# A change to a kernel

A Trainium2 kernel in raw Bass. Each change is traced through the code before it is run; then its result is given, and at the end why.

## The inputs

From the reference program:

~~~python
D_MODEL = 1024
BATCH = 1
SEQ = 1024
DEPTH = 1
DEC_BATCH = 8
DEC_SEQ = 4
PAST_LEN = 2048
PAGE_SIZE = 128
D_MIX = D_MODEL
D_A = D_MIX // 2
N_BLK_A = 8
BLK_W_A = D_A // N_BLK_A
CONV_W = 4
RG_C = 8.0
D_B = D_MIX - D_A
HEAD_DIM = 64
N_HEADS_B = D_B // HEAD_DIM
DILATED_CFG = ((128, 1), (512, 4), (2048, 16))
WIN_MAX = max(w for w, _ in DILATED_CFG)
Q_BLK = 128
ROPE_THETA = 10000.0
N_GROUPS = 4
N_EXP_PER_GROUP = 4
N_EXPERTS = N_GROUPS * N_EXP_PER_GROUP
TOP_K_INNER = 2
D_EXPERT = 512
DN_ALPHA = (2.0 * DEPTH) ** 0.25
DN_BETA = (8.0 * DEPTH) ** -0.25
LN_EPS = 1e-5
NEG_INF = -1e30
kernel_name = "hymba_rglru_dilated_hmoe_step"
F32 = jnp.float32
~~~

The reference program's inputs, by name, type and shape:

~~~text
x_prompt: float32 [1, 1024, 1024]
x_sample: float32 [8, 4, 1024]
state_conv: float32 [8, 3, 512]
state_rglru: float32 [8, 512]
cache_win_k: float32 [8, 2048, 8, 64]
cache_win_v: float32 [8, 2048, 8, 64]
c_prompt: float32 [1, 1024]
c_sample: float32 [8, 1024]
w_ada: float32 [1024, 6144]
b_ada: float32 [6144]
w_in: float32 [1024, 2560]
conv_w: float32 [4, 512]
conv_b: float32 [512]
w_rg_a: float32 [8, 64, 64]
b_rg_a: float32 [8, 64]
w_rg_x: float32 [8, 64, 64]
b_rg_x: float32 [8, 64]
rg_lambda: float32 [512]
g_norm_a: float32 [512]
g_norm_b: float32 [512]
w_out: float32 [1024, 1024]
ln1_g: float32 [1024]
ln1_b: float32 [1024]
w_router_group: float32 [1024, 4]
b_router_group: float32 [4]
w_router_expert: float32 [4, 1024, 4]
b_router_expert: float32 [4, 4]
w_exp_gate: float32 [16, 1024, 512]
w_exp_up: float32 [16, 1024, 512]
w_exp_down: float32 [16, 512, 1024]
ln2_g: float32 [1024]
ln2_b: float32 [1024]
~~~

## The kernel

This version passes the check below. Parts that the changes do not touch are left out, as marked.

~~~python
import math
from contextlib import ExitStack
import numpy as np
import concourse.bass as bass
from concourse import mybir
F32 = mybir.dt.float32
F32R = mybir.dt.float32r
I32 = mybir.dt.int32
ALU = mybir.AluOpType
ACT = mybir.ActivationFunctionType
X = mybir.AxisListType.X
P = 128
D = 1024
KD = D // P
SEQ = 1024
NT = SEQ // P
# ... lines 17 to 19 left out
TOK = SEQ + NS
DA = 512
CT = DA // P
DB = 512
H = 8
HD = 64
PAIRS = H // 2
PAST = 2048
NMOD = 6
NSEQ = 1 + B
# ... lines 30 to 46 left out
ROUTE_PARTS = (("valid", TOK // P + 1), ("before", P), ("restart", NE * (TOK // P + 1)), ("steps", NT),
# ... lines 48 to 51 left out
SKEYS = NEAR + TS * FARM + NS
def aligned(offset):
    return (offset + 31) // 32 * 32
def ds(a, n):
    return bass.ds(a, n)
class Sem:
    def __init__(self, sem, unit=1, credit=0):
        self.sem, self.unit, self.credit = sem, unit, credit
    def at(self, events):
        value = (events + self.credit) * self.unit
        assert not isinstance(value, int) or value > 0, "no wait is needed here"
        return value
# ... lines 64 to 82 left out
def block_semaphores(nc, ctx):
    taken = []
    def new(name):
        taken.append(nc.alloc_semaphore(name))
# ... lines 87 to 92 left out
def program(nc, a, out, dram):
    ctx = ExitStack()
    with ctx:
        def alloc(c):
            return lambda name, shape, dt=F32: c.enter_context(nc.sbuf_tensor(name, shape, dt))
        sb = alloc(ctx)
        ident = sb("ident", [P, P])
        cols = sb("cols", [P, 40])
        silu = sb("silu", [P, KD, NSEQ])
        s_ring0 = [Sem(nc.alloc_semaphore(f"ring{j}"), 16) for j in range(10)]
        s_wo = [Sem(nc.alloc_semaphore(f"wo{j}"), 16) for j in range(4)]
# ... lines 104 to 109 stand in the diff
        with ExitStack() as late:
            sbl = alloc(late)
            at_a = aligned(nc.sbuf_base)
            gelu_in = sbl("gelu_in", [P, CT, TOK])
            ssq = sbl("ssq", [P, NT + 1, CT])
            with ExitStack() as c2:
                sb2 = alloc(c2)
                at_q = aligned(nc.sbuf_base)
                qT = sb2("qT", [P, PAIRS, TOK])
# ... lines 119 to 125 stand in the diff
                ybT = sb2("ybT", [P, PAIRS, TOK])
                at_r = aligned(nc.sbuf_base)
                ring0 = {"at": at_r, "slots": sb2("ring0", [P, 4, 4, DB]),
# ... lines 129 to 135 stand in the diff
                mixing(nc, a, out, dram, ident, cols, gelu_in, ybT, ssq, logits, at_v, split, ring0, s_wo, s_rows, s_fill)
        with ExitStack() as c4:
            sb4 = alloc(c4)
            route = {
                "w": sb4("w12", [P, 2, NT + 1]),
# ... lines 141 to 149 left out
            with ExitStack() as c5:
                sb5 = alloc(c5)
                new_sem = block_semaphores(nc, c5)
                ew = {
                    "gu": sb5("e_wgu", [P, 2, KD, FE]),
                    "down": sb5("e_wd", [P, KF, D]),
                    "s_gate": Sem(new_sem("e_wgate"), 16),
                    "s_up": Sem(new_sem("e_wup"), 16),
                    "s_d": Sem(new_sem("e_wdn"), 16),
                }
                raw = [aligned(nc.sbuf_base) - 4 * KD * FE * i for i in (3, 2, 1)]
                late_x = [nc.alloc_sbuf_tensor_at(f"x1_late{t}", [P, D], F32, offset=raw[t // 4] + 4 * D * (t % 4)) for t in range(NT + 1)]
                late_dg = nc.alloc_sbuf_tensor_at("w_diagonal", [P, 2, NT + 1, P], F32, offset=raw[2] + 4 * D)
# ... lines 163 to 169 stand in the diff
    PIECE = 4 * P * KD
    NSR = B * (CONVW - 1) + B
    NTAIL = B * TS + (CONVW - 1) + 1 + B
    TAIL_S, TAIL_P, TAIL_HP, TAIL_HS = 0, NS, NS + 3, NS + 4
    NTT = NT + 1
    COPIES = (2, 3, 4, 5, 7, 8, 10, 11)
    LAST = 4
    HALF = MW // 2
# ... lines 178 to 180 left out
    BLOCKS = ["X0", "G0", "X1", "G1", "X2", "G2", "X3", "G3"]
    SECTIONS = (2, 1, 0)
    NPIECE = len(BLOCKS) + 4 * len(SECTIONS)
    event = {name: e for e, name in enumerate(EVENTS)}
    with ExitStack() as ctx:
        new_sem = block_semaphores(nc, ctx)
        sb = lambda n, s, dt=F32: ctx.enter_context(nc.sbuf_tensor(n, s, dt))
        ps = lambda n, s: ctx.enter_context(nc.psum_tensor(n, s, F32))
        place = lambda n, s, offset: nc.alloc_sbuf_tensor_at(n, s, F32, offset=offset)
        S = lambda n, unit=1: Sem(new_sem(n), unit)
        at_u = aligned(nc.sbuf_base)
# ... lines 192 to 197 stand in the diff
        at_wa = aligned(nc.sbuf_base)
        wa = sb("wa", [P, CT, P])
        wx = sb("wx", [P, CT, P])
        strow = sb("st_rows", [NTAIL, DA])
        xs = sb("xs", [P, CT, B, CONVW - 1 + TS])
# ... lines 203 to 206 left out
        modS = sb("modS", [P, 2, KD, NSEQ])
        cos = sb("n_cos", [P, NTT, HD // 2])
        sin = sb("n_sin", [P, NTT, HD])
        rot = sb("n_rot", [P, ROT, DB])
        tmp = place("n_tmp", [P, 2, DB], at_wa)
# ... lines 212 to 217 stand in the diff
        cs = place("cs", [NSEQ, D], at_wl + 4 * PIECE)
        cT = place("cT", [P, KD, QROWS], at_wl + 5 * PIECE)
        bias = place("m_bias", [P, 2, HALF], at_wl + 5 * PIECE + 1024)
        rows = place("rows", [40, P], at_wl + 5 * PIECE + 3072)
        mod = place("mod", [P, 2, HALF], at_wl + 3 * PIECE)
        slot = lambda i: at_q + 4 * TOK * i
        xc = [place(f"xc{p}", [P, TOK], slot(p)) for p in range(2)]
        tr, ti, av, tl, hh = (place(n, [P, TOK], slot(2 + i)) for i, n in enumerate(("tr", "ti", "av", "tl", "hh")))
        xa = [place(f"xa{p}", [P, CONVW - 1 + TOK], at_v + 4256 * p) for p in range(2)]
        gg = [place("gg0", [P, TOK], at_v + 2 * 4256), place("gg1", [P, TOK], slot(7))]
        sq = place("sq", [P, TOK], at_v + 2 * 4256 + 4 * TOK)
        sq3 = place("sq3", [P, TOK], slot(2))
# ... lines 230 to 293 left out
        def piece_done(n):
            if n < len(BLOCKS):
                return s_pe, event[BLOCKS[n]] + 1
            section, i = divmod(n - len(BLOCKS), 4)
            return (s_q, NTT * (section + 1)) if i == 3 else (s_pp, 3 * section + i + 1)
        @block.sync
        def _(sp):
# ... lines 301 to 314 left out
            def load_piece(n):
                if n >= RAW:
                    sp.wait_ge(s_wl.sem, s_wl.at(n - RAW + 1))
                if n < len(BLOCKS):
                    c, g = int(BLOCKS[n][1]), BLOCKS[n][0] == "G"
                    src = w_in[:, :, g * DA + c * P:g * DA + (c + 1) * P]
                else:
                    section, i = divmod(n - len(BLOCKS), 4)
# ... lines 323 to 326 left out
            def copy_cache(n):
                b, (src, dst) = n % B, ((kc, ko), (vc, vo))[n // B]
                sp.dma_start(dst[b:b + 1, 0:PAST - TS, :], src[b:b + 1, TS:PAST, :]).then_inc(s_cache.sem, s_cache.unit)
            sp.dma_start(crow[0:1, :], a["c_prompt"]).then_inc(s_c.sem, s_c.unit)
            sp.dma_start(crow[1:NSEQ, :], a["c_sample"]).then_inc(s_c.sem, s_c.unit)
            sp.dma_start(ident[:, :], a["k_ident"]).then_inc(s_c.sem, s_c.unit)
# ... lines 333 to 342 left out
            for j in range(QUAD):
                x, b = divmod(j, 2)
                src = b_ada[:, x * D:(x + 1) * D].rearrange("o (h b m) -> o h b m", h=2, b=2)[:, :, b, :]
                sp.dma_start(bias[QROWS * j:QROWS * j + NSEQ, :, :], src.to_broadcast([NSEQ, 2, HALF])).then_inc(s_bias.sem, s_bias.unit)
# ... lines 347 to 378 left out
                load_piece(n)
                if n in COPIES:
                    copy_cache(copied)
                    copied += 1
            sp.wait_ge(s_qt.sem, s_qt.at(NTT))
# ... lines 384 to 389 stand in the diff
            nc.gpsimd.memset(cT[:, :, :], 0.0).then_inc(s_z.sem, s_z.unit)
            nc.gpsimd.memset(bias[:, :, :], 0.0).then_inc(s_z.sem, s_z.unit)
            nc.gpsimd.memset(wa[:, :, :], 0.0).then_inc(s_z.sem, s_z.unit)
            nc.gpsimd.memset(wx[:, :, :], 0.0).then_inc(s_z.sem, s_z.unit)
            nc.gpsimd.memset(one[:, :], 1.0).then_inc(s_z.sem, s_z.unit)
# ... lines 395 to 398 left out
        def _(pe):
            def turn_x(t):
# ... lines 401 to 405 left out
                for k in range(KD):
                    last = nc.tensor.transpose(psA[:, 2 * (t % 3) + k // 4, (k % 4) * P:(k % 4) * P + n], xt[t % 4][0:n, k * P:(k + 1) * P], ident[0:n, 0:n])
# ... lines 408 to 416 left out
            def turn_mod(h):
# ... lines 418 to 420 left out
                for i in range(2):
                    last = nc.tensor.transpose(psX[:, i * P:(i + 1) * P], mod[:, h, i * P:(i + 1) * P], ident[:, :])
                last.then_inc(s_mt.sem, s_mt.unit)
            def constants_rows():
# ... lines 425 to 427 left out
                nc.tensor.transpose(psX[:, 0:40], rows[:, :], ident[0:40, 0:40])
                for c in range(CT):
                    last = nc.tensor.transpose(psX[:, 64 + c * NSR:64 + (c + 1) * NSR], strow[0:NSR, c * P:(c + 1) * P], ident[0:NSR, 0:NSR])
# ... lines 431 to 439 left out
            def branch(name):
                n, e = BLOCKS.index(name), event[name]
# ... lines 442 to 485 left out
            def turn_tail():
                pe.wait_ge(s_tl.sem, s_tl.at(CT))
                for c in range(CT):
                    last = nc.tensor.transpose(psX[0:NTAIL, c * P:(c + 1) * P], tail[:, c, :], ident[:, :])
                last.then_inc(s_tt.sem, s_tt.unit)
            def product(n):
# ... lines 492 to 499 left out
                for k in range(KD):
                    m = len(BLOCKS) + 4 * section + k // 2
# ... lines 502 to 513 left out
            def turn_qk(m):
# ... lines 515 to 521 left out
                for p in range(PAIRS):
                    last = nc.tensor.transpose(bank[:, p * P:p * P + n], rot[0:n, m % ROT, p * P:(p + 1) * P], ident[0:n, 0:n])
# ... lines 524 to 526 left out
            for k in range(KD):
                last = nc.tensor.transpose(psX[:, k * NSEQ:(k + 1) * NSEQ], cs[:, k * P:(k + 1) * P], ident[0:NSEQ, 0:NSEQ])
# ... lines 529 to 578 left out
        def _(act):
            kp, vp = (out[n].rearrange("o s h d -> (o s) (h d)") for n in ("k_p", "v_p"))
            def upper(n):
                act.wait_ge(s_wr[n % RAW].sem, s_wr[n % RAW].at(n // RAW + 1))
                if n >= RING:
                    s, value = piece_done(n - RING)
                    act.wait_ge(s.sem, s.at(value))
# ... lines 586 to 590 left out
            def scaled(k):
                nc.scalar.activation(xT[:, k, 0:SEQ], xT[:, k, 0:SEQ], ACT.Identity, scale=modS[:, 1, k, 0:1], bias=modS[:, 0, k, 0:1]).then_inc(s_u.sem, s_u.unit)
# ... lines 593 to 608 left out
            def evict_g(c):
# ... lines 610 to 614 left out
                nc.scalar.copy(wide(ga[:, c, :]), chunk(e)).then_inc(s_ae.sem, s_ae.unit)
# ... lines 616 to 618 left out
            def gate_out(name, dst, b):
                c, e = int(name[1]), event[name]
                act.wait_ge(s_pe.sem, s_pe.at(e + 1))
                nc.scalar.activation(wide(dst[:, :]), chunk(e), ACT.Tanh, scale=0.5, bias=sm[:, b, c:c + 1]).then_inc(s_ae.sem, s_ae.unit)
            def decays(c):
                act.wait_ge(s_ae.sem, s_ae.at(event[f"r{c}"] + 1))
                nc.scalar.activation(tl[:, :], tr[:, :], ACT.Tanh, scale=sm[:, 5, c:c + 1], bias=sm[:, 5, c:c + 1]).then_inc(s_ga.sem, s_ga.unit)
                nc.scalar.activation(av[:, :], tr[:, :], ACT.Exp, scale=sm[:, 4, c:c + 1], bias=sm[:, 4, c:c + 1]).then_inc(s_ga.sem, s_ga.unit)
# ... lines 627 to 639 left out
            def ends(c):
# ... lines 641 to 645 left out
                nc.scalar.activation((sq if c < CT - 1 else sq3)[:, :], ga[:, c, :], ACT.Square).then_inc(s_sq.sem, s_sq.unit)
                nc.scalar.copy(tail[:, c, TAIL_HP:TAIL_HP + 1], hh[:, SEQ - 1:SEQ]).then_inc(s_hp.sem, s_hp.unit)
                nc.scalar.copy(tail[:, c, TAIL_HS:], hh[:, SEQ:TOK].rearrange("p (b t) -> p b t", t=TS)[:, :, TS - 1]).then_inc(s_tl.sem, s_tl.unit)
            def evict_v(t):
# ... lines 650 to 657 left out
                nc.scalar.copy(v_all[0:n, t, :], psA[0:n, t % 6, :]).then_inc(s_va.sem, s_va.unit)
                act.wait_ge(s_va.sem, s_va.at(t + 1))
                act.dma_start(vp[t * P:(t + 1) * P, :] if t < NT else dram["v_new"], v_all[0:n, t, :]).then_inc(s_vo.sem, s_vo.unit)
            def turned_qk(m):
# ... lines 662 to 667 left out
                nc.scalar.copy((kT if m < NTT else qT)[:, :, t * P:t * P + n], bank[:, :].rearrange("p (k m) -> p k m", k=PAIRS)[:, :, 0:n]).then_inc(s_qe.sem, s_qe.unit)
                if m < NTT:
                    act.dma_start(kp[t * P:(t + 1) * P, :] if t < NT else dram["k_new"], rot[0:n, m % ROT, :]).then_inc(s_ko[m % ROT].sem, s_ko[m % ROT].unit)
# ... lines 671 to 686 left out
            nc.scalar.activation(sm[:, 0, :], cols[:, LM:LM + CT], ACT.Abs).then_inc(s_sm.sem, s_sm.unit)
# ... lines 688 to 690 left out
            nc.scalar.activation(sm[:, 2, :], sm[:, 1, :], ACT.Ln, bias=1.0).then_inc(s_sm.sem, s_sm.unit)
# ... lines 692 to 745 left out
        def _(v):
# ... lines 747 to 757 left out
            def constant_columns():
                v.wait_ge(s_pr.sem, s_pr.at(1))
                nc.vector.tensor_copy(cols[:, :], psX[:, 0:40]).then_inc(s_co.sem, s_co.unit)
# ... lines 761 to 764 left out
            def decay_constants():
                v.wait_ge(s_co.sem, s_co.at(1))
                v.wait_ge(s_sm.sem, s_sm.at(3))
                st.link(nc.vector.tensor_scalar(sm[:, 3, :], cols[:, LM:LM + CT], -1.0, 0.0, ALU.mult, ALU.max))
# ... lines 769 to 771 left out
                st.after(nc.vector.tensor_scalar(sm[:, 6, :], cols[:, BA:BA + CT], 0.5, None, ALU.mult))
                st.link(nc.vector.tensor_scalar(sm[:, 7, :], cols[:, BX:BX + CT], 0.5, None, ALU.mult))
                nc.vector.tensor_copy(sm[:, 8, :], sm[:, 7, :]).then_inc(s_sm.sem, s_sm.unit)
            def convolution(c):
                x, src = xc[c % 2], xa[c % 2]
                xq = x[:, SEQ:TOK].rearrange("p (b t) -> p b t", t=TS)
# ... lines 778 to 780 left out
                st.link(nc.vector.tensor_copy(xs[:, c, :, CONVW - 1:], src[:, CONVW - 1 + SEQ:].rearrange("p (b t) -> p b t", t=TS)))
                st.after(nc.vector.tensor_copy(tail[:, c, 0:NS].rearrange("p (b t) -> p b t", t=TS), xs[:, c, :, CONVW - 1:]))
                st.after(nc.vector.tensor_copy(tail[:, c, TAIL_P:TAIL_P + 3], src[:, SEQ:SEQ + 3]))
                for j in range(CONVW):
                    wj = cols[:, CV + 4 * j + c:CV + 4 * j + c + 1]
                    sp_, sq_ = src[:, j:j + SEQ], xs[:, c, :, j:j + TS]
                    if j == 0:
                        cb = cols[:, CB + c:CB + c + 1]
                        st.after(nc.vector.tensor_scalar(x[:, 0:SEQ], sp_, wj, cb, ALU.mult, ALU.add))
                        st.link(nc.vector.tensor_scalar(xq, sq_, wj, cb, ALU.mult, ALU.add))
                    elif j < CONVW - 1:
                        st.after(nc.vector.scalar_tensor_tensor(out=x[:, 0:SEQ], in0=sp_, scalar=wj, in1=x[:, 0:SEQ], op0=ALU.mult, op1=ALU.add))
                        st.link(nc.vector.scalar_tensor_tensor(out=xq, in0=sq_, scalar=wj, in1=xq, op0=ALU.mult, op1=ALU.add))
                    else:
                        st.link(nc.vector.scalar_tensor_tensor(out=x[:, 0:SEQ], in0=sp_, scalar=wj, in1=x[:, 0:SEQ], op0=ALU.mult, op1=ALU.add))
                        nc.vector.scalar_tensor_tensor(out=xq, in0=sq_, scalar=wj, in1=xq, op0=ALU.mult, op1=ALU.add).then_inc(s_xc.sem, s_xc.unit)
            def gelu_argument(c):
# ... lines 798 to 800 left out
                nc.vector.scalar_tensor_tensor(out=g, in0=g, scalar=1.0 / 0.044715, in1=ga[:, c, :], op0=ALU.add, op1=ALU.mult).then_inc(s_t2.sem, s_t2.unit)
# ... lines 802 to 804 left out
            def scan(c):
                x, g = xc[c % 2], ga[:, c, :]
# ... lines 807 to 815 left out
                st.after(nc.vector.tensor_tensor_scan(hh[:, 0:SEQ], av[:, 0:SEQ], ti[:, 0:SEQ], 0.0, ALU.mult, ALU.add))
                hq, aq, uq = (z[:, SEQ:TOK].rearrange("p (b t) -> p b t", t=TS) for z in (hh, av, ti))
# ... lines 818 to 853 left out
            nc.vector.tensor_copy(silu[:, :, :], cT[:, :, 0:NSEQ]).then_inc(s_cT.sem, s_cT.unit)
# ... lines 855 to 859 left out
            for h in range(2):
                v.wait_ge(s_mm.sem, s_mm.at(KD * (h + 1)))
                nc.vector.tensor_tensor(mod[:, h, :], psQ[:, 0:HALF], bias[:, h, :], ALU.add).then_inc(s_mod.sem, s_mod.unit)
# ... lines 863 to 870 left out
                xq = xT[:, ks, SEQ:TOK].rearrange("p k (b t) -> p k b t", t=TS)
# ... lines 872 to 906 left out
            for m in range(2 * NTT):
# ... lines 908 to 912 left out
                    lower(19)
                rotate(m)
                if m == 0:
                    v.wait_ge(s_ss.sem, s_ss.at(CT))
                    st.after(nc.vector.tensor_copy(ssq[:, 0:NT, :], psQ[:, 0:NT * CT].rearrange("p (t c) -> p t c", c=CT)))
# ... lines 918 to 924 stand in the diff
    STEPS = PAIRS * NT
    PIECES = GROUPS * KD
    assert STEPS == 2 * PIECES
    HALF = 4
    with ExitStack() as ctx:
        new_sem = block_semaphores(nc, ctx)
# ... lines 931 to 937 stand in the diff
        den = sb("den", [P, 3, 2])
        rB = sb("rB", [P, 2, 2, HD])
        rD = sb("rD", [P, 2, P])
        rden = sb("rden", [P, 2, 2])
        psS = ps("a_psS", [P, 2, 2, 512])
        psT = ps("a_psT", [P, 2, HALF, P])
        psY = ps("a_psY", [P, 2, P])
        psM = ps("a_psM", [P, MW])
        assert RING * QUAD * MW <= 16 * DB
        wring = nc.alloc_sbuf_tensor_at("a_wring", [P, RING, QUAD * MW], F32, offset=ring0["at_far"])
# ... lines 948 to 954 stand in the diff
        s_mw = [S(f"a_mw{p}", 16) for p in range(RING)]
        s_mb = S("a_mb", 16)
        s_mz = S("a_mz")
        s_mm = S("a_mm")
        s_me = S("a_me")
# ... lines 960 to 976 left out
        wide0 = [sum(c == 2 for c in chunks[:s]) for s in range(STEPS + 1)]
        turned = lambda s: 2 * chunk0[s]
        cv = a["cache_win_v"].rearrange("b s h d -> b s (h d)")
        ok, ov = (out[n].rearrange("b s h d -> b s (h d)") for n in ("k_s", "v_s"))
        def width(t, c):
# ... lines 982 to 988 stand in the diff
                sp.dma_start(ov[b:b + 1, 0:PAST - TS, :], cv[b:b + 1, TS:PAST, :]).then_inc(s_cp.sem, s_cp.unit)
            sp.wait_ge(s_mz.sem, s_mz.at(1))
            for n in range(PIECES):
                g, k = divmod(n, KD)
# ... lines 993 to 1000 left out
            for c in range(4):
                rows = a["cache_win_k"][c].rearrange("s h d -> s (h d)")[PAST - NEAR:PAST, :]
                sp.dma_start(ring0["slots"][:, c, :, :], rows.rearrange("(p i) n -> p i n", i=4)).then_inc(s_ring0[c].sem, s_ring0[c].unit)
# ... lines 1004 to 1006 left out
            for c in range(4):
                rows = a["cache_win_k"][c].rearrange("s h d -> s (h d)")[0:PAST - NEAR, :]
                sp.dma_start(ring0["far"][0:FARM, c, :, :], rows.rearrange("(m i) n -> m i n", i=16)[:, 0:4, :]).then_inc(s_ring0[4 + c].sem, s_ring0[4 + c].unit)
            copy(CT + 2)
            copy(CT + 3)
            for g in range(GROUPS):
                sp.wait_ge(s_me.sem, s_me.at(g + 1))
                for j in range(QUAD):
                    at = (FIRST + QUAD * g + j) * MW
                    sp.dma_start(dram["mod"][:, at:at + MW], mod[QROWS * j:QROWS * j + NSEQ, g, :]).then_inc(s_mo.sem, s_mo.unit)
            for dst, new in ((ok, "k_new"), (ov, "v_new")):
                sp.dma_start(dst[:, PAST - TS:PAST, :], dram[new].rearrange("(b t) n -> b t n", t=TS)).then_inc(s_cp.sem, s_cp.unit)
# ... lines 1019 to 1021 left out
            for i in range(2):
                sp.wait_ge(s_s.sem, s_s.at(2 * chunk0[STEPS // 2 * (i + 1)]))
                rows = a["cache_win_k"][4 + i].rearrange("s h d -> s (h d)")[PAST - NEAR:PAST, :]
                sp.dma_start(ring0["in_k"][i][:, :, :], rows.rearrange("(p i) n -> p i n", i=4)).then_inc(s_ring0[8 + i].sem, s_ring0[8 + i].unit)
        @block.gpsimd
        def _(pool):
# ... lines 1028 to 1030 left out
            nc.gpsimd.tensor_copy(cT[:, :, 0:NSEQ], silu[:, :, :]).then_inc(s_cT.sem, s_cT.unit)
            nc.gpsimd.tensor_copy(kown[:, :, :], kT[:, :, SEQ:TOK]).then_inc(s_kown.sem, s_kown.unit)
        @block.tensor
        def _(pe):
            def scores(s, c):
# ... lines 1036 to 1040 left out
                for hh in range(2):
                    half = slice(HD * hh, HD * hh + HD)
                    nc.tensor.matmul(psS[:, hh, k % 2, 0:m], qT[half, p, t * P:(t + 1) * P],
                                     kT[half, p, 512 * c:512 * c + m], start=True, stop=True).then_inc(s_s.sem, s_s.unit)
            def turn(s, c):
                p, t = rows[s]
                for hh in range(2):
# ... lines 1048 to 1052 left out
                    for j in range(width(t, c)):
                        b = HALF * c + j
                        last = nc.tensor.transpose(psT[:, n % 2, j, :], lg[:, s % 3, hh, b * P:(b + 1) * P], ident[:, :])
                    last.then_inc(s_t.sem, s_t.unit)
            def turn_divisor(s):
# ... lines 1058 to 1060 left out
                nc.tensor.transpose(psY[:, 1, :], rB[:, s % 2, :, :].rearrange("p h d -> p (h d)"), ident[:, :]).then_inc(s_rt.sem, s_rt.unit)
            def values(s):
# ... lines 1063 to 1066 left out
                for b in range(t + 1):
                    for hh in range(2):
                        last = nc.tensor.matmul(psY[HD * hh:HD * hh + HD, 0, :], v_all[:, b, (2 * p + hh) * HD:(2 * p + hh + 1) * HD],
# ... lines 1070 to 1100 left out
        def _(v):
            def mask(s, c):
# ... lines 1103 to 1105 left out
                for hh in range(2):
# ... lines 1107 to 1110 left out
                    lo = SEQ - keys + 512 * c
                    nc.vector.tensor_tensor_reduce(
                        out=lg[:, s % 3, hh, 512 * c:512 * c + m], in0=psS[:, hh, k % 2, 0:m], in1=bias[:, lo:lo + m],
# ... lines 1114 to 1131 left out
                if s >= 2:
                    v.wait_ge(s_rt.sem, s_rt.at(s - 1))
                nc.vector.tensor_copy(rB[:, s % 2, :, :], rden[:, s % 2, :].unsqueeze(2).to_broadcast([P, 2, HD])).then_inc(s_rb.sem, s_rb.unit)
            def write(s):
                p, t = rows[s]
# ... lines 1137 to 1143 stand in the diff
                divisor(s)
                if s + 2 < STEPS:
                    mask(s + 2, 0)
                spread(s)
                copy_odd(s, 0)
# ... lines 1149 to 1161 left out
        def _(act):
            def exponential(s, hh):
# ... lines 1164 to 1171 left out
                nc.scalar.activation(lg[:, s % 3, hh, 0:keys], lg[:, s % 3, hh, 0:keys], ACT.Exp, scale=-1.0,
                                     bias=mn[:, s % 3, hh, 0:1], accum_out=den[:, s % 3, hh:hh + 1]).then_inc(s_e.sem, s_e.unit)
# ... lines 1174 to 1198 left out
def sampling(nc, a, ident, qT, kown, v_all, ya, ybT, ssq, at_v, split, ring0, s_ring0, s_wo):
    G = B // 4
    KT_ = 8
    RING = 12
# ... lines 1203 to 1205 left out
    with ExitStack() as ctx:
        new_sem = block_semaphores(nc, ctx)
        sb = lambda n, s, dt=F32: ctx.enter_context(nc.sbuf_tensor(n, s, dt))
        ps = lambda n, s: ctx.enter_context(nc.psum_tensor(n, s, F32))
        place = lambda n, s, offset, dt=F32: nc.alloc_sbuf_tensor_at(n, s, dt, offset=offset)
        S = lambda n, unit=1: Sem(new_sem(n), unit)
        ring1 = sb("s_ring", [P, RING - 10, 4, DB])
        wo = ring0["wo"]
        yah, ybh, yal, ybl = (split[n] for n in ("yah", "ybh", "yal", "ybl"))
        sq = place("s_sqb", [P, CT, SEQ], at_v)
        kTs = sb("s_kTs", [P, 2, 4, PAIRS, P])
        qz = sb("s_qz", [P, B, PAIRS, NS])
        bias = sb("s_bias", [P, SKEYS])
# ... lines 1219 to 1234 left out
        s_in = S("s_in", 16)
        s_b = S("s_b", 16)
        s_ring = [*s_ring0, *(S(f"s_r{j}", 16) for j in range(10, RING))]
# ... lines 1238 to 1270 left out
        at = [0, P, 2 * P, 3 * P] + [NEAR + FARM * i for i in range(4)]
# ... lines 1272 to 1274 left out
        places = [*(ring0["slots"][:, i, :, :] for i in range(4)), *(ring0["far"][:, i, :, :] for i in range(4)),
                  *(r[:, :, :] for r in ring0["in_k"]), *(ring1[:, i, :, :] for i in range(RING - 10))]
# ... lines 1277 to 1289 left out
        def _(sp):
            sp.dma_start(bias[:, :], a["k_sbias"][:, 0, :]).then_inc(s_b.sem, s_b.unit)
            def load(n):
                if n >= RING:
                    s, value = consumed(n - RING)
                    sp.wait_ge(s.sem, s.at(value))
# ... lines 1296 to 1299 left out
            for n in range(10, PIECES):
                if n == 10:
                    sp.dma_start(own[:, :], a["k_own"]).then_inc(s_in.sem, s_in.unit)
                    sp.dma_start(sel[:, :, :], a["k_sel"]).then_inc(s_in.sem, s_in.unit)
                if n == 20:
                    sp.wait_ge(s_lg.sem, s_lg.at(1))
                    sp.dma_start(bias[:, :], a["k_sbias"][:, 1, :]).then_inc(s_b.sem, s_b.unit)
                load(n)
            s, value = consumed(v_piece(1, 0, 3))
            sp.wait_ge(s.sem, s.at(value))
# ... lines 1310 to 1322 left out
        def _(pe):
            def turn(u, h):
# ... lines 1325 to 1329 left out
                for cc in range(2):
# ... lines 1331 to 1333 left out
                    for p in range(PAIRS):
                        last = nc.tensor.transpose(psK[:, 2 * h + cc, p, 0:n], slot(piece)[0:n, i % 4, p * P:(p + 1) * P], ident[0:n, 0:n])
# ... lines 1336 to 1350 left out
            def own_scores(g):
                lo = SKEYS - NS
                for p in range(PAIRS):
                    for c in range(4):
                        last = nc.tensor.matmul(psS[NS * c:NS * (c + 1), 1, lo - 512:SKEYS - 512], qz[:, 4 * g + c, p, :], kown[:, p, :],
                                                start=(p == 0), stop=(p == PAIRS - 1))
                last.then_inc(s_so.sem, s_so.unit)
            def turn_weights(g, r):
# ... lines 1359 to 1368 left out
                for j, i in enumerate(ROUNDS[r]):
                    last = nc.tensor.transpose(turn_to[g][r][0:keys[i], j, :], lg[:, start[i]:start[i] + keys[i]], ident[:, :])
                last.then_inc(s_pt.sem, s_pt.unit)
            def values(g, part):
# ... lines 1373 to 1376 left out
                for i in range(4) if part == 0 else range(4, KT_ + 1):
                    for c in range(4):
# ... lines 1379 to 1383 left out
                        else:
                            rhs = v_all[0:NS, NT, :]
# ... lines 1386 to 1391 left out
            def select(g):
                pe.wait_ge(s_om.sem, s_om.at(g + 1))
                pe.wait_ge(s_in.sem, s_in.at(2))
# ... lines 1395 to 1440 left out
        def _(act):
# ... lines 1442 to 1447 left out
            def upper(x, c):
# ... lines 1449 to 1453 left out
                src, dst = ((ya, yah), (ybT, ybh))[x]
                nc.scalar.copy(dst[:, c, 0:SEQ], src[:, c, 0:SEQ]).then_inc(s_hi.sem, s_hi.unit)
            for u in range(KT_ * G):
                evict(u)
                if u < CT // 2:
                    for c in (2 * u, 2 * u + 1):
                        nc.scalar.activation(sq[:, c, :], ybT[:, c, 0:SEQ], ACT.Square).then_inc(s_sq.sem, s_sq.unit)
                if 7 <= u < 7 + CT:
                    upper(0, u - 7)
                if u == KT_ + 1:
                    act.wait_ge(s_lg.sem, s_lg.at(1))
                    nc.scalar.activation(lg[:, :], lg[:, :], ACT.Exp, scale=-1.0, bias=mn[:, 0:1], accum_out=den[:, 0:1]).then_inc(s_pr.sem, s_pr.unit)
# ... lines 1466 to 1469 left out
            nc.scalar.activation(lg[:, :], lg[:, :], ACT.Exp, scale=-1.0, bias=mn[:, 1:2], accum_out=den[:, 1:2]).then_inc(s_pr.sem, s_pr.unit)
# ... lines 1471 to 1475 left out
        def _(v):
# ... lines 1477 to 1483 left out
            def mask(g):
# ... lines 1485 to 1488 left out
                nc.vector.tensor_tensor_reduce(
                    out=lg[:, :], in0=psS[:, :, :].rearrange("p a n -> p (a n)")[:, 0:SKEYS], in1=bias[:, :],
# ... lines 1491 to 1497 left out
            def row_sums(x):
                if x == 0:
                    st.link(nc.vector.tensor_reduce(rab[:, 0, :], ssq[:, 0:NT, :], X, ALU.add))
# ... lines 1501 to 1513 left out
            def diagonal(x):
# ... lines 1515 to 1517 left out
                nc.vector.tensor_tensor(dg[:, :, :], ident[:, :].unsqueeze(1).to_broadcast([P, NT, P]),
                                        rab[:, x, :].unsqueeze(2).to_broadcast([P, NT, P]), ALU.mult).then_inc(s_dg.sem, s_dg.unit)
            def scale(x, c, parts):
# ... lines 1521 to 1523 left out
                y = (ya, ybT)[x]
                for j, p in enumerate(parts):
                    nc.vector.tensor_tensor(y[:, c, 512 * j:512 * (j + 1)], y[:, c, 512 * j:512 * (j + 1)], p, ALU.mult).then_inc(s_ma.sem, s_ma.unit)
            def lower(x, c):
                v.wait_ge(s_hi.sem, s_hi.at(CT * x + c + 1))
                src, hi, dst = ((ya, yah, yal), (ybT, ybh, ybl))[x]
                nc.vector.tensor_tensor(dst[:, c, 0:SEQ], src[:, c, 0:SEQ], hi[:, c, 0:SEQ], ALU.subtract)
            def weigh(g):
# ... lines 1532 to 1534 left out
                v.wait_ge(s_in.sem, s_in.at(2))
# ... lines 1536 to 1539 left out
            def add(g):
                v.wait_ge(s_y.sem, s_y.at(g + 1))
                src = psS[:, 0, 0:PAIRS * NS].rearrange("p (c n) -> p c n", c=PAIRS)
                if g == 0:
                    nc.vector.tensor_copy(ybT[:, :, SEQ:TOK], src).then_inc(s_yy.sem, s_yy.unit)
                else:
                    v.wait_ge(s_yy.sem, s_yy.at(g))
                    nc.vector.tensor_tensor(ybT[:, :, SEQ:TOK], ybT[:, :, SEQ:TOK], src, ALU.add).then_inc(s_yy.sem, s_yy.unit)
            v.wait_ge(s_z.sem, s_z.at(1))
            for p in range(PAIRS):
                for hh in range(2):
                    part = slice(64 * hh, 64 * hh + 64)
                    h = 2 * p + hh
                    last = nc.vector.tensor_copy(qz[part, :, p, TS * h:TS * (h + 1)],
                                                 qT[part, p, SEQ:TOK].rearrange("p (b t) -> p b t", t=TS))
# ... lines 1555 to 1589 left out
def mixing(nc, a, out, dram, ident, cols, ya, ybT, ssq, logits, at_v, split, ring0, s_wo, s_rows, s_fill):
# ... lines 1591 to 1593 left out
    with ExitStack() as ctx:
        new_sem = block_semaphores(nc, ctx)
        sb = lambda n, s, dt=F32: ctx.enter_context(nc.sbuf_tensor(n, s, dt))
        ps = lambda n, s: ctx.enter_context(nc.psum_tensor(n, s, F32))
        place = lambda n, s, offset, dt=F32: nc.alloc_sbuf_tensor_at(n, s, dt, offset=offset)
        S = lambda n, unit=1: Sem(new_sem(n), unit)
        at_w = ring0["at"] + 2 * 16 * DB
        xt = place("x_xt", [P, 2, D], ring0["at"])
        z = place("x_z", [P, 2, D], ring0["at"] + 8 * D)
        assert ring0["at_far"] == at_w + 4 * 4 * D
        rest = place("x_wo_rest", [P, KD // 2, D], ring0["at_far"])
        wo = lambda i: ring0["wo"][:, i, :] if i < KD // 2 else rest[:, i - KD // 2, :]
        wol = place("x_wol", [P, KD, D], at_w, F32R)
        yah, ybh, yal, ybl = (split[n] for n in ("yah", "ybh", "yal", "ybl"))
        woh = sb("x_woh", [P, KD, D], F32R)
        u2 = place("x_u2", [P, 2, D], at_v)
        u2T = place("x_u2T", [P, KD, P], at_v + 8 * D)
        zz = place("x_zz", [P, D], at_v + 12 * D)
        lt = place("x_lt", [P, P], at_v + 16 * D)
# ... lines 1613 to 1686 left out
        def _(sp):
# ... lines 1688 to 1694 left out
            def store(t):
                n = rows_of(t)
                sp.wait_ge(s_u2.sem, s_u2.at(t + 1))
                sp.dma_start(dram["u2"][t * P:t * P + n, :], u2[0:n, t % 2, :]).then_inc(s_o2[t % 2].sem, s_o2[t % 2].unit)
# ... lines 1699 to 1702 left out
                sp.dma_start(dram["x1"][t * P:t * P + n, :], x1[0:n, t % 2, :]).then_inc(s_o1[t % 2].sem, s_o1[t % 2].unit)
# ... lines 1704 to 1722 left out
            for t in range(NTT):
# ... lines 1724 to 1726 left out
                if t < NT:
                    sp.dma_start(dram["y"][NE * P + FILL * t:NE * P + FILL * (t + 1), :], a["k_zero"]).then_inc(s_fill.sem, s_fill.unit)
# ... lines 1729 to 1749 left out
        def _(v):
# ... lines 1751 to 1775 left out
            def selector():
                st.link(nc.vector.tensor_tensor(sel[:, :], ident[:, 0:NL], ident[:, 32:32 + NL], ALU.add))
                st.link(nc.vector.tensor_tensor(sel[:, :], sel[:, :], ident[:, 64:64 + NL], ALU.add))
                nc.vector.tensor_tensor(sel[:, :], sel[:, :], ident[:, 96:96 + NL], ALU.add).then_inc(s_sel.sem, s_sel.unit)
# ... lines 1780 to 1863 left out
        def _(act):
            def upper_w(i):
                k = FEATURES[i]
                act.wait_ge(s_w[i].sem, s_w[i].at(1))
                nc.scalar.activation(woh[:, i, :], wo(i), ACT.Copy, scale=cols[:, GA + k:GA + k + 1]).then_inc(s_wh.sem, s_wh.unit)
            def deviation(t):
                n = rows_of(t)
                act.wait_ge(s_nm.sem, s_nm.at(t + 1))
                nc.scalar.activation(zz[0:n, :], z[0:n, t % 2, :], ACT.Square, bias=one_of(NM, t), accum_out=one_of(SS, t)).then_inc(s_zz.sem, s_zz.unit)
                act.wait_ge(s_zz.sem, s_zz.at(t + 1))
                nc.scalar.activation(one_of(SS, t), one_of(SS, t), ACT.Sqrt, scale=1.0 / D, bias=eps[0:n, :]).then_inc(s_sd.sem, s_sd.unit)
            def normalize(t):
                zt = z[0:rows_of(t), t % 2, :]
                act.wait_ge(s_nb.sem, s_nb.at(t + 1))
                nc.scalar.activation(zt, zt, ACT.Identity, scale=one_of(RS, t), bias=one_of(NB, t)).then_inc(s_n.sem, s_n.unit)
# ... lines 1879 to 1891 left out
            nc.scalar.activation(sqs[:, :, :], ybT[:, :, sample], ACT.Square).then_inc(s_sq.sem, s_sq.unit)
# ... lines 1893 to 1989 left out
def routing(nc, a, ident, logits, route, ew, new_sem, sb, at_early, at_late, psW, psC, psI):
    NTT = NT + 1
    FAR = 1024.0
    S = lambda n, unit=1, credit=0: Sem(new_sem(n), unit, credit)
    spot = [at_early]
    def early(name, shape, dt=F32):
        at, spot[0] = spot[0], aligned(spot[0] + 4 * math.prod(shape[1:]))
        return nc.alloc_sbuf_tensor_at(name, shape, dt, offset=at)
    table = sb("table", [P, ROUTE])
    at, taken = {}, 0
    for name, wide_ in ROUTE_PARTS:
        at[name] = table[:, taken:taken + wide_]
        taken += wide_
    valid, before, iota = at["valid"], at["before"], at["iota"]
# ... lines 2004 to 2072 left out
    s_in = S("o_in", 16)
# ... lines 2074 to 2089 left out
    def load(sp):
        sp.dma_start(table[:, :], a["k_route"]).then_inc(s_in.sem, s_in.unit)
        for j, name in enumerate(("gate", "up")):
            sp.dma_start(ew["gu"][:, j, :, :], a[f"w_exp_{name}"][0, :, :].rearrange("(k p) f -> p k f", p=P)).then_inc(ew[f"s_{name}"].sem, 16)
    def prepare(pool):
# ... lines 2095 to 2099 left out
        pool.wait_ge(s_in.sem, s_in.at(1))
# ... lines 2101 to 2111 left out
    def sums(pe):
        pe.wait_ge(s_m.sem, s_m.at(1))
        pe.wait_ge(s_in.sem, s_in.at(1))
# ... lines 2115 to 2125 left out
    def slots(v):
# ... lines 2127 to 2162 left out
        v.wait_ge(s_in.sem, s_in.at(1))
# ... lines 2164 to 2179 left out
        st.after(nc.vector.scalar_tensor_tensor(out=spill[:, :], in0=full[:, :], scalar=-float(P), in1=count[:, :], op0=ALU.mult, op1=ALU.add))
# ... lines 2181 to 2191 left out
        st.after(nc.vector.scalar_tensor_tensor(out=jump[:, :], in0=shifted_by[:, :], scalar=float(P), in1=at["small"], op0=ALU.mult, op1=ALU.add))
        st.link(nc.vector.tensor_tensor(full[:, :], full[:, :], spill[:, :], ALU.subtract))
        st.after(nc.vector.scalar_tensor_tensor(out=jump[:, :], in0=start[:, :], scalar=-float(P), in1=jump[:, :], op0=ALU.mult, op1=ALU.add))
        st.link(nc.vector.tensor_scalar(slots_full[:, :], full[:, :], float(P), None, ALU.mult))
        st.after(nc.vector.scalar_tensor_tensor(out=jump[:, :], in0=slots_full[:, :], scalar=-float(P // SMALL), in1=jump[:, :], op0=ALU.mult, op1=ALU.add))
        st.link(nc.vector.tensor_tensor(beyond[:, :, :], slotE[:, :, :], over(slots_full[:, :], NTT), ALU.is_ge))
        st.after(nc.vector.scalar_tensor_tensor(out=moved[:, :, :], in0=slotE[:, :, :], scalar=float(P // SMALL - 1), in1=over(jump[:, :], NTT), op0=ALU.mult, op1=ALU.add))
# ... lines 2199 to 2230 left out
        st.after(nc.vector.scalar_tensor_tensor(out=lead, in0=free_rank[:, :], scalar=0.0, in1=no_full[:, :], op0=ALU.is_equal, op1=ALU.mult))
# ... lines 2232 to 2243 left out
        st.after(nc.vector.scalar_tensor_tensor(out=pair_f[:, 1:2], in0=miss[:, :], scalar=float(NE + 1), in1=pair_f[:, 1:2], op0=ALU.mult, op1=ALU.add))
# ... lines 2245 to 2290 left out
def experts(nc, a, out, dram, ident, logits, route, ew, s_rows, s_fill, tables, s_tables, late_x, s_late):
    with ExitStack() as ctx:
        new_sem = block_semaphores(nc, ctx)
        sb = lambda n, s, dt=F32: ctx.enter_context(nc.sbuf_tensor(n, s, dt))
        ps = lambda n, s: ctx.enter_context(nc.psum_tensor(n, s, F32))
        S = lambda n, unit=1: Sem(new_sem(n), unit)
# ... lines 2297 to 2300 left out
        HALF = KD // 2
# ... lines 2302 to 2371 left out
        load_routes, prepare, place_tokens, exponentials, sums, slots, listed, second_visit, visiting, visited, s_ready, s_all, s_list = routing(
            nc, a, ident, logits, route, ew, new_sem, sb, at_down, at_y, tile_expert(psY[:, 0, :]), tile_expert(psY[:, 1, :]), psH[:, 0, 0:COLS])
# ... lines 2374 to 2392 left out
        def when_new(eng, t, fn, *more):
            b, before = turn_of(eng, t), turn_of(eng, t - 1)
# ... lines 2395 to 2397 left out
        def _(sp):
# ... lines 2399 to 2422 left out
            sp.dma_start(gt[:, :], dram["mod"][0:1, (NMOD - 1) * D:NMOD * D].to_broadcast([P, D])).then_inc(s_tables.sem, s_tables.unit)
# ... lines 2424 to 2432 left out
            for t in range(NT + 1):
# ... lines 2434 to 2443 left out
                sp.dma_start(late_x["rows"][t][0:m, :], dram["x1"][t * P:t * P + m, :]).then_inc(s_late[t].sem, s_late[t].unit)
        @block.scalar
        def _(act):
# ... lines 2447 to 2483 left out
            def y_half(t, half):
# ... lines 2485 to 2488 left out
                act.dma_start(dram["y"][ds(t * P, P), half * 512:(half + 1) * 512], y[:, half, :]).then_inc(s_o[half].sem, s_o[half].unit)
            def y_small(v):
# ... lines 2491 to 2495 left out
                for j in range(QUAD):
                    act.dma_start(dram["y"][ds(FULL * P + e * SMALL, SMALL), j * QD:(j + 1) * QD], ys[SMALL * j:SMALL * (j + 1), :]).then_inc(s_so.sem, 16)
# ... lines 2498 to 2537 left out
            for j in range(QUAD):
                act.dma_start(dram["y"][ds(FULL * P + e * SMALL, SMALL), j * QD:(j + 1) * QD], ys[SMALL * j:SMALL * (j + 1), :]).then_inc(s_so.sem, 16)
# ... lines 2540 to 2688 left out
        def _(pe):
# ... lines 2690 to 2741 left out
            def turn_small_hidden(v):
# ... lines 2743 to 2745 left out
                nc.tensor.transpose(small_h, hs_s[:, :], ident[:, :]).then_inc(s_sht.sem, s_sht.unit)
# ... lines 2747 to 2829 left out
def finish(nc, a, out, dram, ident, route, tables, s_tables, late_x, s_late, s_cache=None, cached=0):
# ... lines 2831 to 2835 left out
    with ExitStack() as ctx:
# ... lines 2837 to 2839 left out
        def sb(name, shape, dt=F32):
            at, spot[0] = spot[0], aligned(spot[0] + 4 * math.prod(shape[1:]))
            return nc.alloc_sbuf_tensor_at(name, shape, dt, offset=at)
        ps = lambda n, s: ctx.enter_context(nc.psum_tensor(n, s, F32))
        S = lambda n, unit=1: Sem(new_sem(n), unit)
# ... lines 2845 to 2878 left out
        def _(sp):
# ... lines 2880 to 2890 left out
            if cached:
                sp.wait_ge(s_cache.sem, s_cache.at(cached))
# ... lines 2893 to 2963 left out
        def _(act):
            act.wait_ge(s_e.sem, s_e.at(1))
            nc.scalar.activation(warm[:, :], eps[:, :], ACT.Sqrt)
            def deviation(t):
# ... lines 2968 to 2971 left out
                nc.scalar.activation(zz[0:n, :], z[0:n, t % LAG, :], ACT.Square, bias=one(NM, t), accum_out=one(SS, t)).then_inc(s_sq.sem, s_sq.unit)
                act.wait_ge(s_sq.sem, s_sq.at(t + 1))
                nc.scalar.activation(one(SS, t), one(SS, t), ACT.Sqrt, scale=1.0 / D, bias=eps[0:n, :]).then_inc(s_sd.sem, s_sd.unit)
            def normalize(t):
# ... lines 2976 to 2979 left out
                nc.scalar.activation(bank(t), zt, ACT.Identity, scale=one(RS, t), bias=one(NB, t)).then_inc(s_n.sem, s_n.unit)
# ... lines 2981 to 2984 left out
def constants():
# ... lines 2986 to 2996 left out
    def bias(count):
# ... lines 2998 to 3043 left out
_SCRATCH = [("mod", (1 + B, NMOD * D)), ("x1", (TOK, D)), ("u2", (TOK, D)),
            ("y", (FULL * P + SMALLS * SMALL, D)), ("k_new", (NS, DB)), ("v_new", (NS, DB))]
def kernel(**inputs):
# ... lines 3047 to 3053 left out
    dram = {n: nc.dram_tensor(f"scratch_{n}", s, F32, kind="Internal").ap() for n, s in _SCRATCH}
# ... lines 3055 to 3057 left out
~~~

## The check

Each version is built for the chip and then run in the instruction-level simulator with its race detector on. The run must end, and the outputs must be finite and agree with the reference within bounds. A version can fail by a data race, a semaphore race, a deadlock, NaN or inf, wrong values, a read of memory that it has not written, or a refusal by the build. The simulator fills memory that was never written with NaN and refuses most reads of bytes that still belong to an earlier tile.

## Change 1, to the kernel above

~~~diff
--- before.py
+++ after.py
@@ -104,6 +104,7 @@
         s_rows = {n: [Sem(nc.alloc_semaphore(f"{n}_rows{p}"), 16) for p in range(2)] for n in ("x1", "u2")}
         s_tables = Sem(nc.alloc_semaphore("tables"), 16)
         s_cache = Sem(nc.alloc_semaphore("cache"), 16)
+        s_window = Sem(nc.alloc_semaphore("window_bias"), 16)
         s_fill = Sem(nc.alloc_semaphore("y_fill"), 16)
         s_late = [Sem(nc.alloc_semaphore(f"late_x1_{t}"), 16) for t in range(NT + 1)]
         logits = sb("logits", [P, NT + 1, NG + NE])
@@ -119,7 +120,7 @@
                 kT = sb2("kT", [P, PAIRS, TOK])
                 at_v = aligned(nc.sbuf_base)
                 v = sb2("v", [P, NT + 1, DB])
-                front(nc, a, out, dram, ident, cols, silu, gelu_in, ssq, qT, kT, v, at_q, at_v, s_cache)
+                window, at_window = front(nc, a, out, dram, ident, cols, silu, gelu_in, ssq, qT, kT, v, at_q, at_v, s_cache, s_window)
                 at_k = at_q + 4 * PAIRS * TOK
                 kown = sb2("k_own", [P, PAIRS, NS])
                 at_b = aligned(nc.sbuf_base)
@@ -129,7 +130,7 @@
                          "at_far": aligned(nc.sbuf_base), "far": sb2("ring_far", [P, 4, 4, DB]),
                          "wo": nc.alloc_sbuf_tensor_at("wo_early", [P, 4, D], F32, offset=at_r + 2 * 16 * DB),
                          "in_k": [nc.alloc_sbuf_tensor_at(f"ring_k{i}", [P, 4, DB], F32, offset=at_k + 2 * i * 4 * TOK) for i in range(2)]}
-                attention(nc, a, out, dram, ident, silu, qT, kT, kown, v, ybT, ring0, s_ring0)
+                attention(nc, a, out, dram, ident, silu, qT, kT, kown, v, ybT, ring0, s_ring0, window, at_window, s_window)
                 split = {n: nc.alloc_sbuf_tensor_at(n, [P, CT, TOK], F32R, offset=at)
                          for n, at in (("yah", at_q), ("ybh", at_q + 4 * CT * TOK), ("yal", at_a), ("ybl", at_b))}
                 sampling(nc, a, ident, qT, kown, v, gelu_in, ybT, ssq, at_v, split, ring0, s_ring0, s_wo)
@@ -163,7 +164,7 @@
                 late_x = {"rows": late_x, "diagonal": late_dg, "end": aligned(nc.sbuf_base)}
                 experts(nc, a, out, dram, ident, logits, route, ew, s_rows, s_fill, tables, s_tables, late_x, s_late)
             finish(nc, a, out, dram, ident, route, tables, s_tables, late_x, s_late, s_cache, 12)
-def front(nc, a, out, dram, ident, cols, silu, ga, ssq, qT, kT, v_all, at_q, at_v, s_cache):
+def front(nc, a, out, dram, ident, cols, silu, ga, ssq, qT, kT, v_all, at_q, at_v, s_cache, s_window):
     CV, CB, BA, BX, LM = 0, 16, 20, 24, 28
     CH = TOK // 3
     RING, RAW = 6, 2
@@ -192,6 +193,7 @@
         uh = sb("u_h", [P, KD, TOK], F32R)
         ul = sb("u_l", [P, KD, TOK], F32R)
         wr = sb("n_wr", [P, RAW, 1024])
+        at_window = aligned(nc.sbuf_base) + 2 * PIECE
         wh = sb("n_wh", [P, RING, 1024], F32R)
         at_wl = aligned(nc.sbuf_base)
         wl = sb("n_wl", [P, RING, 1024], F32R)
@@ -212,6 +214,7 @@
         wada = [[place(f"n_wada{h}{k}", [P, QUAD * HALF], at_u + (2 * (k // 4) + h) * 2 * KD * TOK + (k % 4) * 4 * QUAD * HALF)
                  for k in range(KD)] for h in range(2)]
         xT = place("n_xT", [P, KD, TOK], at_q)
+        window = place("n_window", [P, SEQ], at_window)
         xt = [place(f"n_xt{i}", [P, D], at_v + i * 4 * D) for i in range(4)]
         crow = place("crow", [NSEQ, D], at_wl + 2 * PIECE)
         th = place("th", [NSEQ, D], at_wl + 3 * PIECE)
@@ -384,6 +387,9 @@
             for _ in range(LAST):
                 copy_cache(copied)
                 copied += 1
+            s, value = piece_done(len(BLOCKS) + 6)
+            sp.wait_ge(s.sem, s.at(value))
+            sp.dma_start(window[:, :], a["k_bias"]).then_inc(s_window.sem, s_window.unit)
             sp.wait_ge(s_out.sem, s_out.at(B + 3))
         @block.gpsimd
         def _(pool):
@@ -918,7 +924,8 @@
                     st.link(nc.vector.tensor_copy(ssq[0:NS, NT, :], psQ[0:NS, NT * CT:NTT * CT]))
                     v.wait_ge(s_tt.sem, s_tt.at(1))
                     nc.vector.tensor_copy(strow[:, :], psX[0:NTAIL, :]).then_inc(s_tr.sem, s_tr.unit)
-def attention(nc, a, out, dram, ident, silu, qT, kT, kown, v_all, ybT, ring0, s_ring0):
+        return window, at_window
+def attention(nc, a, out, dram, ident, silu, qT, kT, kown, v_all, ybT, ring0, s_ring0, bias, at_bias, s_window):
     FIRST = 2 * D // MW
     GROUPS = (NMOD * D // MW - FIRST) // QUAD
     RING = 4
@@ -931,7 +938,7 @@
         sb = lambda n, s, dt=F32: ctx.enter_context(nc.sbuf_tensor(n, s, dt))
         ps = lambda n, s: ctx.enter_context(nc.psum_tensor(n, s, F32))
         S = lambda n, unit=1: Sem(new_sem(n), unit)
-        bias = sb("bias", [P, SEQ])
+        kept = sb("bias_kept", [P, (at_bias - aligned(nc.sbuf_base)) // 4 + SEQ])
         lg = sb("lg", [P, 3, 2, SEQ])
         pT = sb("pT", [P, 2, 2, NT, P])
         mn = sb("mn", [P, 3, 2, 2])
@@ -948,7 +955,6 @@
         mbias = sb("a_mbias", [P, GROUPS, MW])
         mod = sb("a_mod", [P, GROUPS, MW])
         cT = sb("a_cT", [P, KD, QROWS])
-        s_in = S("a_in", 16)
         s_cp = S("a_cp", 16)
         s_cT = S("a_cT")
         s_kown = S("a_kown")
@@ -982,7 +988,6 @@
             return min(HALF, t + 1 - HALF * c)
         @block.sync
         def _(sp):
-            sp.dma_start(bias[:, :], a["k_bias"]).then_inc(s_in.sem, s_in.unit)
             w_ada = a["w_ada"].rearrange("(k p) n -> p k n", p=P)
             b_ada = a["b_ada"].rearrange("(o n) -> o n", o=1)
             def copy(b):
@@ -1137,7 +1142,7 @@
                 v.wait_ge(s_rc.sem, s_rc.at(s + 1))
                 v.wait_ge(s_o.sem, s_o.at(s + 1))
                 nc.vector.tensor_tensor(ybT[:, p, t * P:(t + 1) * P], psY[:, 0, :], rD[:, s % 2, :], ALU.mult).then_inc(s_y.sem, s_y.unit)
-            v.wait_ge(s_in.sem, s_in.at(1))
+            v.wait_ge(s_window.sem, s_window.at(1))
             mask(0, 0)
             mask(1, 0)
             for s in range(STEPS):
~~~

### Trace

1. The diff, hunk by hunk.
- Program: a new lasting semaphore `s_window`, unit 16.
- `front` takes `s_window` and returns `window, at_window`.
- `attention` takes both and `s_window`.
- `front` signature.
- `at_window = aligned(nc.sbuf_base) + 2 * PIECE`, taken after `wr` and before `wh`.
- `window`, [P, 1024] fp32, placed there.
- Front's sync queue waits for `piece_done(14)`, loads `k_bias` into `window` and increments `s_window`.
- A `return` at the end of `front`; `bias` and `at_bias` become parameters of `attention`.
- `bias` (4096 B) is replaced by `kept`, a reservation.
- `s_in` and the old load are removed; the vector queue waits on `s_window`.

2. Address of `window`. `PIECE = 4 * P * KD` = 4096 B. `wh` is [P, 6, 1024], so its slot i takes 4096 B at 4096·i. `window` is therefore exactly slot 2 of `wh`. With F the base when `front` is entered (also `at_u`): `uh` 8·1056·4 = 33792, `ul` 33792, `wr` 8192, together 75776. All are multiples of 32. `at_window` = F + 83968, end F + 88064.

3. Which pieces use slot 2? `NPIECE` = 8 + 12 = 20 and the ring is 6 deep, as `if n >= RING: ... piece_done(n - RING)` shows. Slot 2 holds pieces 2, 8 and 14; piece 20 does not exist. Section index 2 uses pieces 16 to 19, slots 4, 5, 0, 1. The late `lower(19)` touches slot 1. So the last user is piece 14.

4. What does the wait name? `len(BLOCKS) + 6` = 14; `divmod(6, 4)` = (1, 2); the result is `(s_pp, 3 * 1 + 2 + 1)` = `s_pp` at 6. That is the right piece. In the passing code the ring asks for pieces up to 19 - 6 = 13, so it reaches `s_pp` 5 for piece 13 but never 6. Does the sixth increment exist? The increments are in the omitted lines 502 to 513. The formula gives three per section, values 1 to 3 for section index 0, and the ring needs 4 and 5 from index 1. The third of index 0, value 3, is needed by piece 16 (16 - 6 = 10, `divmod(2, 4)`, value 3). So the i = 2 increment exists for one section; nothing printed makes section index 1 different. A small doubt stays.

5. Is the write ordered after all accesses to slot 2? The tensor queue reads slot 2 for piece 14; its matmuls complete in program order by the Trainium skill's page "TensorE: Matmul & The Clock Gate", so an increment on the piece's last matmul covers the earlier ones. The scalar write of the upper part and the vector read for the lower part come before those matmuls through the data the matmuls need. The ring gives the same signal to `upper` for overwriting a slot. The new DMA waits for it in its issuing sequencer, before issue. Ordered.

6. Can the sync wait close a cycle? It stands after the full loop of `load_piece`, after `s_qt.at(NTT)`, and after the last four cache copies. `s_qt` at 9 means nine key tiles turned, which needs section index 1 finished, so `s_pp` 6 is already due. Nothing after it on the sync queue feeds the tensor engine's section 2 pieces, as all loads were issued. No cycle.

7. Are other placements in front over F + 83968? `wada` starts at `at_u` with a largest offset 3·16896 + 3·4096 + 4096 = 67072, below 75776. `xT`, `xt`, `xa`, the `slot(i)` buffers stand at `at_q` or `at_v`: slot(7) ends at `at_q` + 8·4224 = `at_q` + 33792 = the end of `kT`. `xt` takes 16384 B of `v`. `crow`, `th`, `cs`, `cT`, `rows`, `mod` are in `wl`. `tmp` is at `wa`. None meets slot 2 of `wh`. The file had no name for the address of `wh` before this diff.

8. Does anything reclaim the bytes between front and the masks? After front the stack returns to F. `kown` 512, `ybT` 16896, `ring0` 32768, `far` 32768: 82944. Attention's base is F + 82944, so the gap to `window` is 1024 B. `kept` has 1024/4 + 1024 = 1280 columns, 5120 B, ending at F + 88064, exactly where `window` ends; the difference is positive, so the shape is valid. `lg` starts at the end. `far` ends at F + 82944. `wring` starts at `at_far` and by its assert fits 16·DB·4 = 32768 B. `in_k` is in `kT`. `kept` is never written. So a load still in flight when front ends meets no other writer.

9. Space. From zero: `ident` 512, `cols` 160, `silu` 288, `logits` 720 padded to 1696 in all; `gelu_in` 18592; `ssq` 144 to 18752 padded; `qT` 35648; `kT` 52544; `v` 70976 = F. Attention: 153920; `kept` 159040; `lg` 183616; `pT` 200000; `mn` 200064; `den` 200096; `rB` 201120; `rD` 202144; `rden` 202176; `mbias` with 2 groups of 512, 206272; `mod` 210368; `cT` 211392. The usable size is about 208 KiB (about 212,800), so about 1,400 B remain, if the base starts near zero. A check independent of that start: front already reaches F + 75776 + 49152 = 195904, then `wa`, `wx`, `strow` 202048, `xs` 202944, `modS` 203520, `cos` 204672, `sin` 206976, `rot` with at least two slots 211072, and the omitted lines must hold more, such as `tail` of 4·44·4 = 704 B and `sm`. That gives about 211.9 kB, above 211392. Front passes at that height, so attention fits also.

10. Read side. `mask` uses `bias[:, lo:lo + m]`, now the parameter `window`, the same [P, SEQ] fp32. All 128 partitions and 1024 columns are written by one DMA. The vector queue starts with `v.wait_ge(s_window.sem, s_window.at(1))` = 16, ahead of `mask(0, 0)`. The Trainium skill's DMA page says only the full 16 means all the data landed; one DMA alone increments this semaphore, so no other increment can meet the wait. It is allocated outside the block's set, so front's exit does not take it back, just as with `s_cache`.

11. Removed names. The printed uses of attention's `s_in` are its creation, load and wait, all removed together. Sampling has its own `s_in` and `bias`. Attention's sync queue now starts with its wait on `s_mz`, which did not depend on the removed load. The `return` is at the level of front's body inside the `with`, so the stack unwinds normally and `window` is bound.

12. After attention, `s_ring` of sampling takes F + 82944 onwards and covers the window. The last mask read is a vector instruction of attention, whose results feed the rest of that block; the old `bias` lay in these same first bytes and was reclaimed in the same way.

13. Weighing. The riskiest access is the DMA into slot 2 of `wh` while section index 2 still runs; it is closed by `piece_done(len(BLOCKS) + 6)`, the slot's last piece. The survival across the phase is closed by `kept` ending at F + 88064. What remains is the unseen sixth `s_pp` increment and the small space margin. The forecast is a pass.

Verdict before the run: it passes the check (chance of passing: 90 in 100).

### Result

The version passed the check.

## Why change 1 passed

A near version read memory that it had not written, or went out of bounds:

~~~text
RuntimeError: Attempt to read data for sbuf tensor bias (id: 83) accessed memory that's potentially conflicting with
  - n_window_67 (line 190, 
~~~

From that version to this one:

~~~diff
--- before.py
+++ after.py
@@ -121,5 +121,5 @@
                 at_v = aligned(nc.sbuf_base)
                 v = sb2("v", [P, NT + 1, DB])
-                at_window = front(nc, a, out, dram, ident, cols, silu, gelu_in, ssq, qT, kT, v, at_q, at_v, s_cache, s_window)
+                window, at_window = front(nc, a, out, dram, ident, cols, silu, gelu_in, ssq, qT, kT, v, at_q, at_v, s_cache, s_window)
                 at_k = at_q + 4 * PAIRS * TOK
                 kown = sb2("k_own", [P, PAIRS, NS])
@@ -131,5 +131,5 @@
                          "wo": nc.alloc_sbuf_tensor_at("wo_early", [P, 4, D], F32, offset=at_r + 2 * 16 * DB),
                          "in_k": [nc.alloc_sbuf_tensor_at(f"ring_k{i}", [P, 4, DB], F32, offset=at_k + 2 * i * 4 * TOK) for i in range(2)]}
-                attention(nc, a, out, dram, ident, silu, qT, kT, kown, v, ybT, ring0, s_ring0, at_window, s_window)
+                attention(nc, a, out, dram, ident, silu, qT, kT, kown, v, ybT, ring0, s_ring0, window, at_window, s_window)
                 split = {n: nc.alloc_sbuf_tensor_at(n, [P, CT, TOK], F32R, offset=at)
                          for n, at in (("yah", at_q), ("ybh", at_q + 4 * CT * TOK), ("yal", at_a), ("ybl", at_b))}
@@ -925,6 +925,6 @@
                     v.wait_ge(s_tt.sem, s_tt.at(1))
                     nc.vector.tensor_copy(strow[:, :], psX[0:NTAIL, :]).then_inc(s_tr.sem, s_tr.unit)
-        return at_window
-def attention(nc, a, out, dram, ident, silu, qT, kT, kown, v_all, ybT, ring0, s_ring0, at_window, s_window):
+        return window, at_window
+def attention(nc, a, out, dram, ident, silu, qT, kT, kown, v_all, ybT, ring0, s_ring0, bias, at_bias, s_window):
     FIRST = 2 * D // MW
     GROUPS = (NMOD * D // MW - FIRST) // QUAD
@@ -939,7 +939,5 @@
         ps = lambda n, s: ctx.enter_context(nc.psum_tensor(n, s, F32))
         S = lambda n, unit=1: Sem(new_sem(n), unit)
-        spare = at_window - aligned(nc.sbuf_base)
-        before = sb("bias_before", [P, spare // 4])
-        bias = sb("bias", [P, SEQ])
+        kept = sb("bias_kept", [P, (at_bias - aligned(nc.sbuf_base)) // 4 + SEQ])
         lg = sb("lg", [P, 3, 2, SEQ])
         pT = sb("pT", [P, 2, 2, NT, P])
~~~

`window` is filled in `front`, at `at_window`, and read in `attention` after front's stack has been released. The easiest place to break was the name under which those bytes are read.

The near version allocated `bias_before` and then a fresh `bias = sb("bias", [P, SEQ])`. Its `spare` is 1024 bytes, so `bias` started exactly where `n_window` lies. The address was right, but the bytes had been written under `n_window`. The message refuses a read of "sbuf tensor bias" as conflicting with `n_window_67`. The rule comes from the message and the stated check: the simulator refuses most reads, through another tensor, of bytes that still belong to an earlier tile.

This version has `return window, at_window` and passes that handle in as the parameter `bias`, so the masks read the tensor the DMA wrote. `kept` takes 1280 columns only to hold the 5120 bytes up to the window's end; no printed line reads or writes it.

`v.wait_ge(s_window.sem, s_window.at(1))` orders the load before the masks, and `piece_done(len(BLOCKS) + 6)` orders it after slot 2's last weights. By address alone the near version would read the same bytes on a chip; that was not run.

The trace in hindsight. Step 10 decided it, with the read through "the parameter `window`"; step 8 added that `kept` "is never written" and ends at the window's end. The trace did not say why a fresh tensor over the same address would be refused, and step 13 ranked the slot 2 DMA as riskiest. Steps 4 and 5 rested on the left-out `s_pp` increments and matmuls. Step 9 assumed at least two `rot` slots, the sizes of `tail` and `sm`, and a base near zero. The pass settles that the sixth `s_pp` increment occurs and that the space suffices in this build.

To carry over. When a buffer is filled in one phase and read in the next at a fixed address, check that the read uses the very tensor that was written and that the later reservation over its bytes is neither read nor written.
